# A change to a kernel

A Trainium2 kernel in Tile. Each change is traced through the code before it is run; then its result is given, and at the end why.

## The inputs

From the reference program:

~~~python
D_MODEL = 1024
BATCH = 1
SEQ = 256
DEPTH = 1
N_HEADS = 8
HEAD_DIM = D_MODEL // N_HEADS
ATTN_WIDTH = N_HEADS * HEAD_DIM
CONV_WIDTH = D_MODEL
CONV_KERNEL = 31
MOBA_BLOCK = 256
MOBA_TOPK = 3
Q_CHUNK = 64
D_FF = -(-8 * D_MODEL // (3 * 256)) * 256
EPS = 1e-6
IN_SPLITS = (CONV_WIDTH, CONV_WIDTH, ATTN_WIDTH, ATTN_WIDTH, ATTN_WIDTH, D_MODEL, D_MODEL)
IN_WIDTH = sum(IN_SPLITS)
kernel_name = 'hybrid_conformer_conv_moba_swiglu'
_first_inputs = setup_inputs
_narrow_inputs = setup_inputs
_drawn_inputs = setup_inputs
def setup_inputs(seed: int = 0) -> dict:
    key = jax.random.key(seed)
    ks = jax.random.split(key, 20)
    f32 = jnp.float32
    def nrm(k, shape, fan_in):
        return jax.random.normal(k, shape, f32) * (fan_in ** -0.5)
    def gain(k, shape):
        return 1.0 + 0.01 * jax.random.normal(k, shape, f32)
    def bias(k, shape):
        return 0.01 * jax.random.normal(k, shape, f32)
    return {
        'x': jax.random.normal(ks[0], (BATCH, SEQ, D_MODEL), f32),
        'norm1_g': gain(ks[1], (DEPTH, D_MODEL)),
        'w_in': nrm(ks[2], (DEPTH, D_MODEL, IN_WIDTH), D_MODEL),
        'dw_w': nrm(ks[3], (DEPTH, CONV_KERNEL, CONV_WIDTH), CONV_KERNEL),
        'dw_b': bias(ks[4], (DEPTH, CONV_WIDTH)),
        'conv_ln_g': gain(ks[5], (DEPTH, CONV_WIDTH)),
        'conv_ln_b': bias(ks[6], (DEPTH, CONV_WIDTH)),
        'w_conv_out': nrm(ks[7], (DEPTH, CONV_WIDTH, D_MODEL), CONV_WIDTH),
        'q_norm_g': gain(ks[8], (DEPTH, HEAD_DIM)),
        'k_norm_g': gain(ks[9], (DEPTH, HEAD_DIM)),
        'w_attn_out': nrm(ks[10], (DEPTH, ATTN_WIDTH, D_MODEL), ATTN_WIDTH),
        'w_out': nrm(ks[11], (DEPTH, D_MODEL, D_MODEL), D_MODEL),
        'norm2_g': gain(ks[12], (DEPTH, D_MODEL)),
        'w_ffn_gate': nrm(ks[13], (DEPTH, D_MODEL, D_FF), D_MODEL),
        'w_ffn_up': nrm(ks[14], (DEPTH, D_MODEL, D_FF), D_MODEL),
        'w_ffn_down': nrm(ks[15], (DEPTH, D_FF, D_MODEL), D_FF),
    }
def setup_inputs(seed=0):
    import zlib
    import numpy as np
    out = dict(_first_inputs(seed))
    spreads = {}
    factors = {'norm1_g': 8.0,
     'dw_b': 7.615,
     'conv_ln_g': 8.0,
     'conv_ln_b': 8.0,
     'q_norm_g': 8.0,
     'k_norm_g': 8.0,
     'norm2_g': 8.0}
    for name, (base, spread) in spreads.items():
        noise = np.random.default_rng([zlib.crc32(name.encode()), seed]).standard_normal(out[name].shape)
        drawn = base * np.exp(spread * noise) if base else spread * noise
        out[name] = __import__('jax').numpy.asarray(drawn.astype(out[name].dtype))
    for name, factor in factors.items():
        out[name] = (out[name] * factor).astype(out[name].dtype)
    return out
def setup_inputs(seed=0):
    out = dict(_narrow_inputs(seed))
    wider = {'dw_b': 4.81, 'conv_ln_g': 7.59, 'conv_ln_b': 7.52, 'norm2_g': 4.64}
    for name, times in wider.items():
        mean = out[name].mean()
        out[name] = (mean + times * (out[name] - mean)).astype(out[name].dtype)
    return out
def setup_inputs(seed=0):
    import zlib
    import numpy as np
    out = dict(_drawn_inputs(seed))
    spreads = {}
    factors = {}
    for name, (base, spread) in spreads.items():
        noise = np.random.default_rng([zlib.crc32(name.encode()), seed]).standard_normal(out[name].shape)
        drawn = base * np.exp(spread * noise) if base else spread * noise
        out[name] = __import__('jax').numpy.asarray(drawn.astype(out[name].dtype))
    for name, factor in factors.items():
        out[name] = (out[name] * factor).astype(out[name].dtype)
    return out
~~~

## The kernel

This version passes the check below. Lines that stand in the diff are not repeated here, as marked.

~~~python
from collections import defaultdict
from contextlib import ExitStack
import concourse.bass as bass
import concourse.tile as tile
from concourse import mybir
from concourse.masks import make_identity
from concourse._compat import with_exitstack
F32 = mybir.dt.float32
F32R = mybir.dt.float32r
BF16 = mybir.dt.bfloat16
AF = mybir.ActivationFunctionType
ALU = mybir.AluOpType
PSUM = bass.MemoryType.PSUM
P = 128
D = 1024
S = 256
T = S // P
H = 8
KC = 31
FF = 2816
KD = D // P
# ... lines 22 to 27 stand in the diff
C_DB, C_LG, C_LB, C_G2 = (KD * i for i in range(4))
# ... lines 29 to 85 stand in the diff
            at["dma"] += 1
    def on_pool(i):
        return POOL_FROM <= i < POOL_TO and i % POOL_EVERY == POOL_EVERY - 1
# ... lines 89 to 96 stand in the diff
                if i == 0:
                    split_x(part.start)
                nc.scalar.copy(hi[i][:, part, :], r[:, part, :])
                eng.tensor_sub(lo[i][:, part, :], r[:, part, :], hi[i][:, part, :].bitcast(F32))
            at["split"] += 1
    def pair(name):
        return (
# ... lines 104 to 133 stand in the diff
    nc.gpsimd.memset(mone, -1.0)
    dist = cst.tile([P, 3, P], F32, name="dist")
    for b, base in ((0, 0), (1, -P), (2, 0)):
        nc.gpsimd.iota(dist[:, b, :], pattern=[[1, P]], base=base, channel_multiplier=-1,
                       allow_small_or_imprecise_dtypes=True)
    for b in (0, 2):
        nc.gpsimd.affine_select(out=dist[:, b, :], in_=dist[:, b, :], compare_op=ALU.is_ge, fill=-BIG,
                                base=0, pattern=[[-1, P]], channel_multiplier=1)
# ... lines 142 to 183 stand in the diff
            load["turn"] += 1
            ch = live[load["turn"] % len(live)]
            conv_tap(ch)
# ... lines 187 to 231 stand in the diff
        for t in range(T):
            for j in range(2):
                nc.tensor.transpose(tr[:, t, j * P : (j + 1) * P], cacc[2 * p + j][:, t * P : (t + 1) * P], ident)
# ... lines 235 to 241 stand in the diff
            nc.vector.bn_aggr(mv[:, t, :], bst[:, t])
        rsqrt_mean(lr, mv[:, :, 1], 1, T)
        for t in range(T):
            nc.vector.tensor_scalar(yt[0][:, t, :], yt[0][:, t, :], mv[:, t, 0:1], lr[:, t : t + 1],
                                    op0=ALU.subtract, op1=ALU.mult)
    def norm_back(k2):
        if not yT:
            yT[0] = pair("y")
        yh, yl = yT[0]
        tr = bank(f"yb{k2}", 2, S)
        sl = sm.tile([P, 2, S], F32, tag="u", name=f"sl{k2}")
        for j in range(2):
            for t in range(T):
                nc.tensor.transpose(tr[:, j, t * P : (t + 1) * P],
                                    yt[0][:, t, (k2 + j) * P : (k2 + j + 1) * P], ident)
        for j in range(2):
            k = k2 + j
            nc.scalar.activation(sl[:, j, :], tr[:, j, :], AF.Silu, bias=prm[:, C_LB + k : C_LB + k + 1],
                                 scale=prm[:, C_LG + k : C_LG + k + 1])
        nc.scalar.copy(yh[:, k2 : k2 + 2, :], sl)
        nc.vector.tensor_sub(yl[:, k2 : k2 + 2, :], sl, yh[:, k2 : k2 + 2, :].bitcast(F32))
    vs = {}
    qk = {}
    def normed(name, b):
        def done(slot, acc):
            st = {}
            def squares(t):
                if t == 0:
# ... lines 270 to 283 stand in the diff
                o = qk[name, b]
                for h in range(4):
                    nc.scalar.activation(o[:, t, h * P : (h + 1) * P], acc[t][:, h * P : (h + 1) * P], AF.Copy,
                                         scale=st["m"][:, t, h : h + 1])
            late[slot + 1].append(lambda: squares(0))
            late[slot + 2].append(lambda: squares(1))
            late[slot + 2].append(root)
            late[slot + 3].append(lambda: scale(0))
            pre[slot + 4].append(lambda: scale(1))
        return done
    def v_done(b):
        def done(slot, acc):
# ... lines 296 to 306 stand in the diff
        vh = slice(h * P, (h + 1) * P)
        halves = ((0, slice(0, 1)), (1, slice(1, 3)))
        s = {}
        def turn():
            tq = bank(f"tq{h}", 4, P)
# ... lines 312 to 323 stand in the diff
            nc.tensor.matmul(s["sc"][:, 1:3, :], s["q"][:, P:], s["k"], start=True, stop=True)
            most()
        def most():
            s["nmx"] = sm.tile([P, T], F32, tag="nmx", name=f"nmx{h}")
            for t, b in halves:
                nc.vector.tensor_tensor_reduce(s["bias"][:, b, :], s["sc"][:, b, :], s["bias"][:, b, :], scale=-1.0,
# ... lines 330 to 336 stand in the diff
                                     accum_out=den[:, t : t + 1])
            nc.gpsimd.tensor_tensor(den, den, mone, op=ALU.pow)
        def divide():
            for t, b in halves:
                nc.scalar.activation(s["p"][:, b, :], s["p"][:, b, :], AF.Copy, scale=s["den"][:, t : t + 1])
        def turn_p():
# ... lines 343 to 349 stand in the diff
                aoT[0] = pair("ao")
            pv = bank(f"pv{h}", S)
            nc.tensor.matmul(pv, vs[0][:, 0, vh], s["pT"][:, 0:2, :], start=True, stop=False)
            nc.tensor.matmul(pv[:, P:], vs[0][:, 1, vh], s["pT"][:, 2, :], start=False, stop=True)
            nc.scalar.copy(aoT[0][0][:, h, :], pv)
            nc.vector.tensor_sub(aoT[0][1][:, h, :], pv, aoT[0][0][:, h, :].bitcast(F32))
        for i in (first, slot, slot + 4, slot + 5):
            busy[i] += 1
        pe_side[first] += 0.45
        pe_side[slot] += 0.65
        pe_side[slot + 4] += 0.35
        pe_side[slot + 5] += 0.65
        dve_side[slot] += 0.7
        dve_side[slot + 5] += 0.35
        jobs[first].append(turn)
        jobs[slot].append(score)
        pre[slot + 2].append(expo)
# ... lines 367 to 505 stand in the diff
    def between(i, part):
        if i == 0:
            load_x(part.start, part.stop)
            if part.stop == G:
                load_x(2, 4)
# ... lines 511 to 619 stand in the diff
    feed, args = {}, []
    for name, a in arrays.items():
# ... lines 622 to 629 stand in the diff
~~~

## The check

Each version is built for the chip and then run in the instruction-level simulator with its race detector on. The run must end, and the outputs must be finite and agree with the reference within bounds. A version can fail by a data race, a semaphore race, a deadlock, NaN or inf, wrong values, a read of memory that it has not written, or a refusal by the build. The simulator fills memory that was never written with NaN and refuses most reads of bytes that still belong to an earlier tile. Tile gives a tile its slot at its first write; tiles of one tag take their slots in the order in which the code first writes them, while other ready work may be reordered; a deadlock over slots is found when the kernel is built.

## Change 1, to the kernel above

~~~diff
--- before.py
+++ after.py
@@ -22,6 +22,7 @@
 KF = FF // P
 CW = 512
 G = 2
+U = 8
 EPS = 1e-6
 BIG = 1e30
 N_DW = KD * KC
@@ -29,57 +30,62 @@
 C_QG = 4 * KD
 C_KG = C_QG + 1
 C_DW = C_KG + 1
-N_PAR = C_DW + N_DW
+N_PAR = 384
 RAW_BUFS = 5
-POOL_FROM, POOL_TO = 12, 60
+POOL_FROM, POOL_TO = 10, 58
 POOL_EVERY = 2
-SPL_BUFS = 8
-AHEAD = 6
+SPL_BUFS = 7
+AHEAD = 5
+RAW_CONV = 3
+RAW_FF = 3
+N_FROM = 6
 HEAD_STEP = ((0, 3, 6, 9), (0, 3, 5, 7))
-SLOT = 2.6
-LOW_PART = 1.14
-TAP = 0.4
-TAP_ALONE = 0.53
+SLOT = 2.75
+LOW_PART = 1.28
+TAP = 0.39
+TAP_ALONE = 0.45
 LAG = 1.0
-REFILL = 2
 WARM = 8
 TABLE_SLOT = 57
-class Chunk:
-    def __init__(self, name, w, lhs, nk, done):
-        self.name, self.w, self.lhs, self.nk, self.done = name, w, lhs, nk, done
+class Rows:
+    def __init__(self, name, w, act, nk, done):
+        self.name, self.w, self.act, self.nk, self.done = name, w, act, nk, done
+        self.acc = None
+class Cols:
+    def __init__(self, name, w, act, nk, done):
+        self.name, self.w, self.act, self.nk, self.done = name, w, act, nk, done
         self.acc = None
 @with_exitstack
-def hybrid_block(ctx: ExitStack, tc: tile.TileContext, x, xT, par, w_in, w_co, w_ao, w_o, w_gu, w_dn, out):
+def hybrid_block(ctx: ExitStack, tc: tile.TileContext, xT, par, w_cv, w_qkv, w_g, w_co, w_ao, w_o, w_gu, w_dn, out):
     nc = tc.nc
-    cst = ctx.enter_context(tc.tile_pool(name="cst", bufs=1))
     wp = ctx.enter_context(tc.tile_pool(name="wp", bufs=1))
     t8 = ctx.enter_context(tc.tile_pool(name="t8", bufs=2))
+    cst = ctx.enter_context(tc.tile_pool(name="cst", bufs=1))
     sm = ctx.enter_context(tc.tile_pool(name="sm", bufs=2))
     ps = ctx.enter_context(tc.tile_pool(name="ps", bufs=1, space=PSUM))
     early = ctx.enter_context(ExitStack())
     ea = early.enter_context(tc.tile_pool(name="ea", bufs=1))
     ctx.enter_context(tc.manual_schedule())
     def bank(name, *shape):
-        return ps.tile([P, *shape], F32, tag="tr", bufs=2, name=name)
+        return ps.tile([P, *shape], F32, tag="tr", bufs=4, name=name)
     slots = []
     pre, jobs, post, late = (defaultdict(list) for _ in range(4))
     busy = defaultdict(int)
     pe_side, dve_side = defaultdict(float), defaultdict(float)
-    def add(*chunks):
-        n = chunks[0].nk // G
-        parts = [range(n)] if len(chunks) == 1 else [range(n // 2), range(n // 2, n)]
-        for part in parts:
-            for c in chunks:
-                slots.extend((c, g) for g in part)
+    def add(c):
+        n = c.nk // G if isinstance(c, Rows) else c.w.shape[0]
+        slots.extend((c, g) for g in range(n))
     raw, hi, lo = {}, {}, {}
     at = {"dma": 0, "split": 0}
+    def shape_of(i):
+        return (G, CW) if isinstance(slots[i][0], Rows) else (U, P)
     def parts(i):
-        return [slice(j, j + 1) for j in range(G)] if i < 3 else [slice(0, G)]
+        return [slice(j, j + 1) for j in range(G)] if i < 3 else [slice(None)]
     def stream_dma(upto):
         while at["dma"] < min(upto, len(slots)):
             i = at["dma"]
             c, g = slots[i]
-            raw[i] = wp.tile([P, G, CW], F32, tag="raw", bufs=RAW_BUFS, name=f"raw{i}")
+            raw[i] = wp.tile([P, *shape_of(i)], F32, tag="raw", bufs=RAW_BUFS, name=f"raw{i}")
             for part in parts(i):
                 nc.sync.dma_start(raw[i][:, part, :], c.w[g][:, part, :])
                 between(i, part)
@@ -89,8 +95,8 @@
     def stream_split(upto):
         while at["split"] < min(upto, len(slots)):
             i = at["split"]
-            hi[i] = wp.tile([P, G, CW], F32R, tag="whi", bufs=SPL_BUFS, name=f"whi{i}")
-            lo[i] = wp.tile([P, G, CW], F32R, tag="wlo", bufs=SPL_BUFS, name=f"wlo{i}")
+            hi[i] = wp.tile([P, *shape_of(i)], F32R, tag="whi", bufs=SPL_BUFS, name=f"whi{i}")
+            lo[i] = wp.tile([P, *shape_of(i)], F32R, tag="wlo", bufs=SPL_BUFS, name=f"wlo{i}")
             r = raw.pop(i)
             eng = nc.gpsimd if on_pool(i) else nc.vector
             for part in parts(i):
@@ -104,30 +110,41 @@
             t8.tile([P, KD, S], F32R, tag="t8h", name=name + "h"),
             t8.tile([P, KD, S], F32R, tag="t8l", name=name + "l"),
         )
-    def mm3(c, i, g, t, acc=None, cols=slice(0, CW), first=0, last=None):
-        xh, xl = c.lhs()
-        acc = c.acc[t] if acc is None else acc
-        last = c.nk - 1 if last is None else last
+    def mm_rows(c, i, g, t):
+        xh, xl = c.act()
         tok = slice(t * P, (t + 1) * P)
         for j in range(G):
             k = g * G + j
-            nc.tensor.matmul(acc, xh[:, k, tok], hi[i][:, j, cols], start=(k == first), stop=False)
-            nc.tensor.matmul(acc, xl[:, k, tok], hi[i][:, j, cols], start=False, stop=False)
-            nc.tensor.matmul(acc, xh[:, k, tok], lo[i][:, j, cols], start=False, stop=(k == last))
+            nc.tensor.matmul(c.acc[t], xh[:, k, tok], hi[i][:, j, :], start=(k == 0), stop=False)
+            nc.tensor.matmul(c.acc[t], xl[:, k, tok], hi[i][:, j, :], start=False, stop=False)
+            nc.tensor.matmul(c.acc[t], xh[:, k, tok], lo[i][:, j, :], start=False, stop=(k == c.nk - 1))
+    def mm_cols(c, i, g, units, slot):
+        xh, xl = c.act()
+        for u in units:
+            n, k = divmod(g * U + u, c.nk)
+            if k == 0:
+                c.acc = ps.tile([P, S], F32, tag="mm", bufs=4, name=f"{c.name}{n}")
+            nc.tensor.matmul(c.acc, hi[i][:, u, :], xh[:, k, :], start=(k == 0), stop=False)
+            nc.tensor.matmul(c.acc, hi[i][:, u, :], xl[:, k, :], start=False, stop=False)
+            nc.tensor.matmul(c.acc, lo[i][:, u, :], xh[:, k, :], start=False, stop=(k == c.nk - 1))
+            if k == c.nk - 1:
+                c.done(slot, n, c.acc)
     prm = cst.tile([P, N_PAR], F32, name="prm")
-    xt = ea.tile([P, KD, S + 1], F32, tag="vs", name="xt")
-    xs = cst.tile([P, T, D], F32, name="xs")
+    xt = cst.tile([P, KD, S], F32, name="xt")
+    g1 = cst.tile([P, KD], F32, name="g1")
     warm = cst.tile([P, CW], BF16, name="warm")
     nc.vector.memset(warm, 0.0)
     tiny = cst.tile([P, 1], F32, name="tiny")
     def load_table(func):
         nc.scalar.activation(tiny, warm[:, :1], func)
-    load_table(AF.Sigmoid)
+    load_table(AF.Tanh)
     wps = bank("wps", CW)
     for _ in range(WARM):
         nc.tensor.matmul(wps, warm[:, :P], warm, start=True, stop=True)
     ident = cst.tile([P, P], F32, name="ident")
     make_identity(nc, ident)
+    allone = cst.tile([P, P], F32, name="allone")
+    nc.gpsimd.memset(allone, 1.0)
     mhalf = cst.tile([P, 8], F32, name="mhalf")
     nc.gpsimd.memset(mhalf, -0.5)
     mone = cst.tile([P, T], F32, name="mone")
@@ -142,42 +159,86 @@
     def rsqrt_mean(o, ss, n, width):
         nc.gpsimd.tensor_scalar(o, ss, 1.0 / n, EPS, op0=ALU.mult, op1=ALU.add)
         nc.gpsimd.tensor_tensor(o, o, mhalf[:, :width], op=ALU.pow)
-    xg, aoT, yT, mT, hT = {}, {}, {}, {}, {}
+    xg, xn, aoT, yT, mT, hT, hn = {}, {}, {}, {}, {}, {}, {}
     rstd = cst.tile([P, T], F32, name="rstd")
-    rhalf = cst.tile([P, T], F32, name="rhalf")
-    rstd2 = cst.tile([P, T], F32, name="rstd2")
     gqs = cst.tile([P, 1], F32, name="gqs")
+    row = {}
     def r1(t):
         return rstd[:, t : t + 1]
-    cacc, ca = {}, {}
+    def row_norm(which, sq):
+        def sums():
+            ss = bank(f"ss{which}", T)
+            for t in range(T):
+                nc.tensor.matmul(ss[:, t : t + 1], sq[:, t * P : (t + 1) * P], allone[:, :1], start=True, stop=True)
+            nc.vector.tensor_scalar(rstd, ss, 1.0 / D, EPS, op0=ALU.mult, op1=ALU.add)
+            nc.gpsimd.tensor_tensor(rstd, rstd, mhalf[:, :T], op=ALU.pow)
+            row["d"] = sm.tile([P, S], F32, tag="diag", bufs=1, name=f"diag{which}")
+            for t in range(T):
+                nc.gpsimd.tensor_scalar_mul(row["d"][:, t * P : (t + 1) * P], ident, r1(t))
+        def spread():
+            rb = bank(f"rb{which}", S)
+            for t in range(T):
+                nc.tensor.matmul(rb[:, t * P : (t + 1) * P], allone, row["d"][:, t * P : (t + 1) * P],
+                                 start=True, stop=True)
+            row[which] = cst.tile([P, S], F32, tag="row", bufs=1, name=f"row{which}")
+            nc.scalar.copy(row[which], rb)
+        return sums, spread
+    def normalize(src, g, to, k2, which):
+        n = sm.tile([P, 2, S], F32, tag="u", name=f"n{which}{k2}")
+        ks = slice(k2, k2 + 2)
+        for j in range(2):
+            nc.vector.scalar_tensor_tensor(n[:, j, :], src[:, k2 + j, :], g(k2 + j), row[which],
+                                           op0=ALU.mult, op1=ALU.mult)
+        nc.scalar.copy(to[0][:, ks, :], n)
+        nc.vector.tensor_sub(to[1][:, ks, :], n, to[0][:, ks, :].bitcast(F32))
+    def g1_of(k):
+        return g1[:, k : k + 1]
+    def g2_of(k):
+        return prm[:, C_G2 + k : C_G2 + k + 1]
+    cin, cacc, th = {}, {}, {}
     yt = {}
     bst = sm.tile([P, T, 4, 6], F32, bufs=1, name="bst")
     mv = sm.tile([P, T, 2], F32, bufs=1, name="mv")
     lr = sm.tile([P, T], F32, bufs=1, name="lr")
-    chains = [{"j": None, "k": 0, "next": b} for b in range(2)]
+    chains = [{"j": None, "k": 0} for _ in range(2)]
+    ready, ended = [], set()
     load = {"pe": 0.0, "dve": 0.0, "turn": 0}
-    def clear(ch):
-        j = ch["next"]
-        cv = ch["cv"] = ps.tile([P, KC - 1 + S], F32, tag=f"cv{j % 2}", bufs=1, name=f"cv{j}")
-        nc.vector.memset(cv[:, : KC - 1], 0.0)
-    def refill(ch):
-        j, cv = ch["next"], ch["cv"]
-        for t in range(T):
-            nc.tensor.transpose(cv[:, KC - 1 + t * P : KC - 1 + (t + 1) * P],
-                                ca[j // 2][:, t, (j % 2) * P : (j % 2 + 1) * P], ident)
-        cacc[j] = ea.tile([P, S], F32, tag="cacc", bufs=4, name=f"cacc{j}")
-        ch["j"], ch["k"], ch["next"] = j, 0, j + 2
+    def conv_done(slot, n, acc):
+        j, up = divmod(n, 2)
+        scaled = j < RAW_CONV
+        def gate():
+            th[j] = sm.tile([P, S], F32, tag="e0", bufs=3, name=f"th{j}")
+            src = acc
+            if scaled:
+                src = sm.tile([P, S], F32, tag="e2", name=f"cg{j}")
+                nc.vector.tensor_mul(src, acc, row["x"])
+            nc.scalar.activation(th[j], src, AF.Tanh, scale=0.5)
+        def value():
+            src = acc
+            if scaled:
+                src = sm.tile([P, S], F32, tag="e2", name=f"cu{j}")
+                nc.vector.tensor_mul(src, acc, row["x"])
+            cin[j] = ea.tile([P, KC - 1 + S], F32, tag="cin", bufs=8, name=f"cin{j}")
+            nc.gpsimd.memset(cin[j][:, : KC - 1], 0.0)
+            nc.vector.scalar_tensor_tensor(cin[j][:, KC - 1 :], th[j], 1.0, src, op0=ALU.add, op1=ALU.mult)
+            ready.append(j)
+        (pre if not scaled else late)[slot + 1].append(value if up else gate)
+        dve_side[slot + 1] += (0.48 if up else 0.0) + (0.48 if scaled else 0.0)
     def conv_tap(ch):
         j, k = ch["j"], ch["k"]
         w = prm[:, C_DW + j * KC + k : C_DW + j * KC + k + 1]
-        src = ch["cv"][:, k : k + S]
+        src = cin[j][:, k : k + S]
         if k == 0:
+            cacc[j] = ea.tile([P, S], F32, tag="cacc", bufs=4, name=f"cacc{j}")
             nc.vector.tensor_scalar(cacc[j], src, w, prm[:, C_DB + j : C_DB + j + 1], op0=ALU.mult, op1=ALU.add)
         else:
             nc.vector.scalar_tensor_tensor(cacc[j], src, w, cacc[j], op0=ALU.mult, op1=ALU.add)
         ch["k"] += 1
     def run_taps(slot, until):
         while load["dve"] + TAP <= until:
+            for ch in chains:
+                if ch["j"] is None and ready:
+                    ch["j"], ch["k"] = ready.pop(0), 0
             live = [ch for ch in chains if ch["j"] is not None]
             if not live:
                 return
@@ -187,45 +248,20 @@
             load["dve"] += TAP if len(live) > 1 else TAP_ALONE
             if ch["k"] == KC:
                 j, ch["j"] = ch["j"], None
-                want_refill(slot, ch)
-                if j % 2:
-                    last = j == KD - 1
-                    at_ = slot + 3
+                ended.add(j)
+                if j ^ 1 in ended:
+                    last = len(ended) == KD
+                    at_ = slot + 2
                     while not last and busy[at_] > 1:
                         at_ += 1
                     busy[at_] += 1
-                    jobs[at_].append(lambda p=j // 2: norm_stats(p))
+                    jobs[at_].append(lambda p=j // 2, last=last: norm_stats(p, last))
                     pe_side[at_] += 0.45
                     dve_side[at_] += 0.7
                     if last:
                         for i in range(4):
                             (post if i % 2 else jobs)[at_ + 2 + i // 2].append(lambda i=i: norm_back(2 * i))
-    def want_refill(slot, ch):
-        j = ch["next"]
-        if j < KD and j // 2 in ca:
-            clear(ch)
-            slot += REFILL
-            post[slot].append(lambda: refill(ch))
-            pe_side[slot] += 0.25
-            dve_side[slot] += 0.1
-    def conv_done(p):
-        def done(slot, acc):
-            first = slot + (2 if p == 0 else 1)
-            def gate():
-                a = ea.tile([P, T, 256], F32, tag="ca", bufs=4, name=f"ca{p}")
-                for t in range(T):
-                    sg = sm.tile([P, 256], F32, tag="e0", name=f"csg{p}{t}")
-                    nc.scalar.activation(sg, acc[t][:, :256], AF.Sigmoid, scale=r1(t))
-                    nc.vector.scalar_tensor_tensor(a[:, t, :], acc[t][:, 256:], r1(t), sg, op0=ALU.mult, op1=ALU.mult)
-                ca[p] = a
-                for ch in chains:
-                    if ch["j"] is None and ch["next"] // 2 == p:
-                        clear(ch)
-                        (jobs[first + 2] if p == 0 else post[first]).append(lambda ch=ch: refill(ch))
-            pre[first].append(gate)
-            dve_side[first] += 0.8
-        return done
-    def norm_stats(p):
+    def norm_stats(p, last):
         if not yt:
             yt[0] = ea.tile([P, T, D], F32, tag="yt", name="yt")
         tr = bank(f"ytr{p}", T, 256)
@@ -235,7 +271,7 @@
         nc.scalar.copy(yt[0][:, :, p * 256 : (p + 1) * 256], tr)
         for t in range(T):
             nc.vector.bn_stats(bst[:, t, p, :], tr[:, t, :])
-        if p == KD // 2 - 1:
+        if last:
             norm_scale()
     def norm_scale():
         for t in range(T):
@@ -270,14 +306,12 @@
                     st["sq"] = sm.tile([P, T, 4], F32, tag="sq", name="sq")
                 sq = st["sq"]
                 for h in range(4):
-                    junk = sm.tile([P, P], F32, tag="junk", name="junk")
-                    nc.scalar.activation(junk, acc[t][:, h * P : (h + 1) * P], AF.Square, scale=r1(t),
+                    junk = ea.tile([P, P], F32, tag="junk", bufs=2, name="junk")
+                    nc.scalar.activation(junk, acc[t][:, h * P : (h + 1) * P], AF.Square,
                                          accum_out=sq[:, t, h : h + 1])
             def root():
                 m = st["m"] = sm.tile([P, T, 4], F32, tag="m", name="m")
                 rsqrt_mean(m.rearrange("p t h -> p (t h)"), st["sq"].rearrange("p t h -> p (t h)"), P, 8)
-                for t in range(T):
-                    nc.gpsimd.tensor_scalar_mul(m[:, t, :], m[:, t, :], r1(t))
             def scale(t):
                 if t == 0:
                     qk[name, b] = ea.tile([P, T, CW], F32, tag=name, name=f"{name}{b}")
@@ -296,11 +330,17 @@
             def evac(t):
                 if not vs:
                     vs[0] = ea.tile([P, T, D], F32, tag="vs", name="vs")
-                nc.scalar.activation(vs[0][:, t, b * CW : (b + 1) * CW], acc[t], AF.Copy, scale=r1(t))
-            late[slot + 1].append(lambda: evac(0))
-            late[slot + 2].append(lambda: evac(1))
+                nc.scalar.activation(vs[0][:, t, b * CW : (b + 1) * CW], acc[t], AF.Copy,
+                                     scale=1.0 if b else r1(t))
+            late[slot + 1 if b else N_FROM - 1].append(lambda: evac(0))
+            late[slot + 2 if b else N_FROM].append(lambda: evac(1))
+        return done
+    def k_done(b):
+        def done(slot, acc):
+            normed("k", b)(slot, acc)
             for i in range(4):
-                head(slot + 1 + i, slot + 2 + HEAD_STEP[b][i], 4 * b + i)
+                first = slot + 5 + i
+                head(first, first + 1 + (HEAD_STEP[b][i] - i), 4 * b + i)
         return done
     def head(first, slot, h):
         hs = slice((h % 4) * P, (h % 4 + 1) * P)
@@ -312,12 +352,12 @@
             for i, n in enumerate("qk"):
                 for t in range(T):
                     nc.tensor.transpose(tq[:, 2 * i + t, :], qk[n, h // 4][:, t, hs], ident)
-            s["q"] = sm.tile([P, S], F32, tag="qT", bufs=4, name=f"qT{h}")
-            s["k"] = sm.tile([P, S], F32, tag="kT", bufs=4, name=f"kT{h}")
+            s["q"] = ea.tile([P, S], F32, tag="qT", bufs=4, name=f"qT{h}")
+            s["k"] = ea.tile([P, S], F32, tag="kT", bufs=4, name=f"kT{h}")
             nc.scalar.activation(s["q"], tq[:, 0:2, :], AF.Copy, scale=gqs)
             nc.scalar.activation(s["k"], tq[:, 2:4, :], AF.Copy, scale=prm[:, C_KG : C_KG + 1])
         def score():
-            s["bias"] = sm.tile([P, 3, P], F32, tag="bias", name=f"bias{h}")
+            s["bias"] = ea.tile([P, 3, P], F32, tag="bias", bufs=2, name=f"bias{h}")
             nc.scalar.mul(s["bias"], dist, 2.0 ** (-8.0 * (h + 1) / H))
             s["sc"] = bank(f"sc{h}", 4, P)
             nc.tensor.matmul(s["sc"][:, 0, :], s["q"][:, :P], s["k"][:, :P], start=True, stop=True)
@@ -330,7 +370,7 @@
                                                scalar=3.0e38, op0=ALU.add, op1=ALU.min,
                                                accum_out=s["nmx"][:, t : t + 1])
         def expo():
-            p = s["p"] = sm.tile([P, 3, P], F32, tag="p", name=f"p{h}")
+            p = s["p"] = ea.tile([P, 3, P], F32, tag="p", bufs=2, name=f"p{h}")
             den = s["den"] = sm.tile([P, T], F32, tag="den", name=f"den{h}")
             for t, b in halves:
                 nc.scalar.activation(p[:, b, :], s["bias"][:, b, :], AF.Exp, bias=s["nmx"][:, t : t + 1], scale=-1.0,
@@ -343,7 +383,7 @@
             tp = bank(f"tp{h}", 4, P)
             for i in range(3):
                 nc.tensor.transpose(tp[:, i, :], s["p"][:, i, :], ident)
-            s["pT"] = sm.tile([P, 3, P], F32, tag="pT", name=f"pT{h}")
+            s["pT"] = ea.tile([P, 3, P], F32, tag="pT", bufs=2, name=f"pT{h}")
             nc.scalar.copy(s["pT"], tp[:, 0:3, :])
         def values():
             if not aoT:
@@ -367,139 +407,115 @@
         pre[slot + 3].append(divide)
         jobs[slot + 4].append(turn_p)
         jobs[slot + 5].append(values)
-    sgs = ea.tile([P, 2, T, D], F32, tag="sgs", name="sgs")
+    sgs = ea.tile([P, 2, KD, S], F32, tag="sgs", name="sgs")
     mg = sgs[:, 1]
-    def gate_done(i, b):
-        def done(slot, acc):
-            def evac():
-                for t in range(T):
-                    nc.scalar.activation(sgs[:, i, t, b * CW : (b + 1) * CW], acc[t], AF.Tanh,
-                                         scale=rhalf[:, t : t + 1])
-            pre[slot + 1].append(evac)
-        return done
-    def attn_done(b):
-        cols = slice(b * CW, (b + 1) * CW)
-        def done(slot, acc):
-            def evac():
-                for t in range(T):
-                    nc.vector.scalar_tensor_tensor(mg[:, t, cols], mg[:, t, cols], 1.0, acc[t],
-                                                   op0=ALU.add, op1=ALU.mult)
+    def gate_done(slot, n, acc):
+        i, j = divmod(n, KD)
+        pre[slot + 1].append(lambda: nc.scalar.activation(sgs[:, i, j, :], acc, AF.Tanh, scale=0.5))
+    def attn_done(slot, j, acc):
+        late[slot + 1].append(lambda: nc.vector.scalar_tensor_tensor(mg[:, j, :], mg[:, j, :], 1.0, acc,
+                                                                    op0=ALU.add, op1=ALU.mult))
+        dve_side[slot + 1] += 0.48
+    def merge_done(slot, j, acc):
+        def evac():
+            if not mT:
+                mT[0] = pair("m")
+            mh, ml = mT[0]
+            u = sm.tile([P, S], F32, tag="e1", name=f"u{j}")
+            nc.vector.scalar_tensor_tensor(u, sgs[:, 0, j, :], 1.0, acc, op0=ALU.add, op1=ALU.mult)
+            nc.vector.tensor_add(u, mg[:, j, :], u)
+            nc.scalar.activation(mh[:, j, :], u, AF.Copy, scale=0.5)
+            nc.vector.scalar_tensor_tensor(ml[:, j, :], u, 0.5, mh[:, j, :].bitcast(F32),
+                                           op0=ALU.mult, op1=ALU.subtract)
+        pre[slot + 1].append(evac)
+    s2 = cst.tile([P, S], F32, name="s2")
+    def out_done(slot, j, acc):
+        def evac():
+            if not hT:
+                hT[0] = pair("h")
+            hh, hl = hT[0]
+            nc.vector.tensor_add(xt[:, j, :], xt[:, j, :], acc)
+            nc.scalar.activation(hh[:, j, :], xt[:, j, :], AF.Copy, scale=g2_of(j))
+            nc.vector.scalar_tensor_tensor(hl[:, j, :], xt[:, j, :], g2_of(j), hh[:, j, :].bitcast(F32),
+                                           op0=ALU.mult, op1=ALU.subtract)
+        def squares():
+            sq = s2 if j == 0 else sm.tile([P, S], F32, tag="e2", name=f"hsq{j}")
+            nc.scalar.activation(sq, xt[:, j, :], AF.Square)
+            if j:
+                nc.vector.tensor_add(s2, s2, sq)
+        pre[slot + 1].append(evac)
+        pre[slot + 1].append(squares)
+        if j == KD - 1:
+            sums, spread = row_norm("h", s2)
+            post[slot + 1].append(sums)
+            post[slot + 2].append(spread)
+            hn[0] = None
+            for i in range(KD // 2):
+                late[slot + 3 + i].append(lambda i=i: norm_h(i))
+    def norm_h(i):
+        if hn[0] is None:
+            hn[0] = pair("hn")
+        normalize(xt, g2_of, hn[0], 2 * i, "h")
+    ff, fs = {}, {}
+    def ffn_done(slot, n, acc):
+        j, up = divmod(n, 2)
+        scaled = j < RAW_FF
+        def gate():
+            src = acc
+            if scaled:
+                src = sm.tile([P, S], F32, tag="e2", name=f"fg{j}")
+                nc.vector.tensor_mul(src, acc, row["h"])
+            fs[j] = sm.tile([P, S], F32, tag="e0", bufs=3, name=f"fs{j}")
+            nc.scalar.activation(fs[j], src, AF.Silu)
+        def value():
+            if not ff:
+                early.close()
+                late_pool = ctx.enter_context(tc.tile_pool(name="ff", bufs=1))
+                ff[0] = (late_pool.tile([P, KF, S], F32R, name="fh"), late_pool.tile([P, KF, S], F32R, name="fl"))
+            fh, fl = ff[0]
+            src = acc
+            if scaled:
+                src = sm.tile([P, S], F32, tag="e2", name=f"fu{j}")
+                nc.vector.tensor_mul(src, acc, row["h"])
+            f = sm.tile([P, S], F32, tag="e1", name=f"f{j}")
+            nc.vector.tensor_mul(f, src, fs[j])
+            nc.scalar.copy(fh[:, j, :], f)
+            nc.vector.tensor_sub(fl[:, j, :], f, fh[:, j, :].bitcast(F32))
+        step = 3 if scaled and j == 0 else 1
+        late[slot + step].append(value if up else gate)
+    def down_done(slot, j, acc):
+        def evac():
+            o = sm.tile([P, S], F32, tag="e2", name=f"o{j}")
+            nc.vector.tensor_add(o, acc, xt[:, j, :])
+            nc.sync.dma_start(out[j * P : (j + 1) * P, :], o)
+        if slot == len(slots) - 1:
+            ends.append(evac)
+        else:
             late[slot + 1].append(evac)
-        return done
-    def merge_done(b):
-        cols = slice(b * CW, (b + 1) * CW)
-        def done(slot, acc):
-            def evac():
-                for t in range(T):
-                    u = sm.tile([P, CW], F32, tag="u", name=f"u{b}{t}")
-                    nc.vector.scalar_tensor_tensor(u, sgs[:, 0, t, cols], 1.0, acc[t], op0=ALU.add, op1=ALU.mult)
-                    nc.vector.tensor_add(mg[:, t, cols], mg[:, t, cols], u)
-            def turn():
-                if not mT:
-                    mT[0] = pair("m")
-                mh, ml = mT[0]
-                for k2 in (4 * b, 4 * b + 2):
-                    tr = bank(f"mtr{k2}", 2, S)
-                    for j in range(2):
-                        for t in range(T):
-                            nc.tensor.transpose(tr[:, j, t * P : (t + 1) * P],
-                                                mg[:, t, (k2 + j) * P : (k2 + j + 1) * P], ident)
-                    nc.scalar.activation(mh[:, k2 : k2 + 2, :], tr, AF.Copy, scale=0.5)
-                    nc.vector.scalar_tensor_tensor(ml[:, k2 : k2 + 2, :], tr, 0.5, mh[:, k2 : k2 + 2, :].bitcast(F32),
-                                                   op0=ALU.mult, op1=ALU.subtract)
-            pre[slot + 1].append(evac)
-            jobs[slot + 2].append(turn)
-        return done
-    s2 = sm.tile([P, T, 2], F32, bufs=1, name="s2")
-    def out_done(b):
-        cols = slice(b * CW, (b + 1) * CW)
-        def done(slot, acc):
-            def evac():
-                for t in range(T):
-                    nc.vector.tensor_add(xs[:, t, cols], xs[:, t, cols], acc[t])
-            def turn():
-                if not hT:
-                    hT[0] = pair("h")
-                hh, hl = hT[0]
-                for k2 in (4 * b, 4 * b + 2):
-                    tr = bank(f"htr{k2}", 2, S)
-                    for j in range(2):
-                        for t in range(T):
-                            nc.tensor.transpose(tr[:, j, t * P : (t + 1) * P],
-                                                xs[:, t, (k2 + j) * P : (k2 + j + 1) * P], ident)
-                    for j in range(2):
-                        k = k2 + j
-                        g = prm[:, C_G2 + k : C_G2 + k + 1]
-                        nc.scalar.activation(hh[:, k, :], tr[:, j, :], AF.Copy, scale=g)
-                        nc.vector.scalar_tensor_tensor(hl[:, k, :], tr[:, j, :], g, hh[:, k, :].bitcast(F32),
-                                                       op0=ALU.mult, op1=ALU.subtract)
-            def squares():
-                for t in range(T):
-                    junk = sm.tile([P, CW], F32, tag="u", name="junk2")
-                    nc.scalar.activation(junk, xs[:, t, cols], AF.Square, accum_out=s2[:, t, b : b + 1])
-                if b:
-                    nc.vector.tensor_add(rstd2, s2[:, :, 0], s2[:, :, 1])
-                    rsqrt_mean(rstd2, rstd2, D, T)
-            pre[slot + 1].append(evac)
-            jobs[slot + 2].append(turn)
-            late[slot + 2].append(squares)
-        return done
-    ff = {}
-    def ffn_done(c):
-        def done(slot, acc):
-            f = {}
-            def gate():
-                for t in range(T):
-                    r = rstd2[:, t : t + 1]
-                    sg = sm.tile([P, 256], F32, tag="e0", name=f"fs{c}{t}")
-                    nc.scalar.activation(sg, acc[t][:, :256], AF.Silu, scale=r)
-                    f[t] = sm.tile([P, 256], F32, tag="e1", name=f"f{c}{t}")
-                    nc.vector.scalar_tensor_tensor(f[t], acc[t][:, 256:], r, sg, op0=ALU.mult, op1=ALU.mult)
-            def turn():
-                if not ff:
-                    early.close()
-                    late_pool = ctx.enter_context(tc.tile_pool(name="ff", bufs=1))
-                    ff[0] = (late_pool.tile([P, KF, S], F32R, name="fh"), late_pool.tile([P, KF, S], F32R, name="fl"))
-                fh, fl = ff[0]
-                k2 = slice(2 * c, 2 * c + 2)
-                tr = bank(f"ftr{c}", 2, S)
-                for j in range(2):
-                    for t in range(T):
-                        nc.tensor.transpose(tr[:, j, t * P : (t + 1) * P], f[t][:, j * P : (j + 1) * P], ident)
-                nc.scalar.copy(fh[:, k2, :], tr)
-                nc.vector.tensor_sub(fl[:, k2, :], tr, fh[:, k2, :].bitcast(F32))
-            pre[slot + 1].append(gate)
-            jobs[slot + 2].append(turn)
-        return done
-    def store(b, t, acc, cols=slice(0, CW)):
-        to = slice(b * CW + cols.start, b * CW + cols.stop)
-        o = sm.tile([P, cols.stop - cols.start], F32, tag="u", name=f"o{b}{t}{cols.start}")
-        nc.vector.tensor_add(o, acc, xs[:, t, to])
-        nc.sync.dma_start(out[t * P : (t + 1) * P, to], o)
-    def down_done(b):
-        def done(slot, acc):
-            if b == 0:
-                late[slot + 1].append(lambda: [store(b, t, acc[t]) for t in range(T)])
-        return done
-    for p in range(KD // 2):
-        add(Chunk(f"conv{p}", w_in[p], lambda: xg[0], KD, conv_done(p)))
-    for b in range(2):
-        add(Chunk(f"q{b}", w_in[4 + b], lambda: xg[0], KD, normed("q", b)))
-        add(Chunk(f"k{b}", w_in[6 + b], lambda: xg[0], KD, normed("k", b)))
-        add(Chunk(f"v{b}", w_in[8 + b], lambda: xg[0], KD, v_done(b)))
-    for i in range(2):
-        for b in range(2):
-            add(Chunk(f"g{i}{b}", w_in[10 + 2 * i + b], lambda: xg[0], KD, gate_done(i, b)))
-    for b in range(2):
-        add(Chunk(f"ao{b}", w_ao[b], lambda: aoT[0], KD, attn_done(b)))
-    add(*(Chunk(f"co{b}", w_co[b], lambda: yT[0], KD, merge_done(b)) for b in range(2)))
-    add(*(Chunk(f"wo{b}", w_o[b], lambda: mT[0], KD, out_done(b)) for b in range(2)))
-    ffn = [Chunk(f"gu{c}", w_gu[c], lambda: hT[0], KD, ffn_done(c)) for c in range(FF // 256)]
-    add(*ffn[:2])
-    for c in ffn[2:]:
-        add(c)
-    for b in range(2):
-        add(Chunk(f"dn{b}", w_dn[b], lambda: ff[0], KF, down_done(b)))
+    ends = []
+    def by_x(early_):
+        return lambda: xg[0] if early_ else xn[0]
+    def qkv(name, b, done):
+        add(Rows(f"{name}{b}", w_qkv[2 * "qkv".index(name) + b], by_x(name == "v" and b == 0), KD, done))
+    qkv("v", 0, v_done(0))
+    conv_slot = len(slots)
+    class Conv(Cols):
+        pass
+    conv = Conv("conv", w_cv, None, KD, conv_done)
+    add(conv)
+    qkv("q", 0, normed("q", 0))
+    qkv("k", 0, k_done(0))
+    qkv("q", 1, normed("q", 1))
+    qkv("k", 1, k_done(1))
+    qkv("v", 1, v_done(1))
+    add(Cols("g", w_g, by_x(False), KD, gate_done))
+    add(Cols("ao", w_ao, lambda: aoT[0], KD, attn_done))
+    add(Cols("co", w_co, lambda: yT[0], KD, merge_done))
+    add(Cols("wo", w_o, lambda: mT[0], KD, out_done))
+    gu = Cols("gu", w_gu, None, KD, ffn_done)
+    gu_slot = len(slots)
+    add(gu)
+    add(Cols("dn", w_dn, lambda: ff[0], KF, down_done))
     xg[0] = pair("xg")
     def load_x(k0, k1):
         nc.sync.dma_start(xt[:, k0:k1, :], xT[:, k0:k1, :])
@@ -511,109 +527,112 @@
         elif i < KD // 2 - 1 and part.stop == G:
             load_x(2 * i + 2, 2 * i + 4)
     def split_x(k):
-        g = xt[:, k, S:]
-        nc.scalar.activation(xg[0][0][:, k, :], xt[:, k, :S], AF.Copy, scale=g)
-        nc.vector.scalar_tensor_tensor(xg[0][1][:, k, :], xt[:, k, :S], g, xg[0][0][:, k, :].bitcast(F32),
+        nc.scalar.activation(xg[0][0][:, k, :], xt[:, k, :], AF.Copy, scale=g1_of(k))
+        nc.vector.scalar_tensor_tensor(xg[0][1][:, k, :], xt[:, k, :], g1_of(k), xg[0][0][:, k, :].bitcast(F32),
                                        op0=ALU.mult, op1=ALU.subtract)
+    nc.scalar.dma_start(g1, par[:, N_PAR : N_PAR + KD])
     stream_dma(AHEAD)
-    sq = ea.tile([P, 2, S], F32, tag="yt", name="sq0")
+    sq1 = ea.tile([P, 2, S], F32, tag="yt", name="sq1")
     def square(q):
         if q == 0:
-            nc.scalar.activation(sq, xt[:, :2, :S], AF.Square)
+            nc.scalar.activation(sq1, xt[:, :2, :], AF.Square)
             return
         s = sm.tile([P, 2, S], F32, tag="u", name=f"xsq{q}")
-        nc.scalar.activation(s, xt[:, 2 * q : 2 * q + 2, :S], AF.Square)
-        nc.gpsimd.tensor_add(sq, sq, s)
+        nc.scalar.activation(s, xt[:, 2 * q : 2 * q + 2, :], AF.Square)
+        nc.vector.tensor_add(sq1, sq1, s)
         if q == KD // 2 - 1:
-            nc.gpsimd.tensor_add(sq[:, 0, :], sq[:, 0, :], sq[:, 1, :])
-    for i in range(6):
+            nc.vector.tensor_add(sq1[:, 0, :], sq1[:, 0, :], sq1[:, 1, :])
+    for i in range(AHEAD):
         stream_split(i + 1)
         for k in (2 * i + 2, 2 * i + 3):
             if k < KD:
                 split_x(k)
-        if i >= 2:
-            square(i - 2)
-    ones = cst.tile([P, 1], F32, name="ones")
-    nc.gpsimd.memset(ones, 1.0)
-    def first_norm():
-        ss = bank("ss", T)
-        for t in range(T):
-            nc.tensor.matmul(ss[:, t : t + 1], sq[:, 0, t * P : (t + 1) * P], ones, start=True, stop=True)
-        nc.vector.tensor_scalar(rstd, ss, 1.0 / D, EPS, op0=ALU.mult, op1=ALU.add)
-        nc.gpsimd.tensor_tensor(rstd, rstd, mhalf[:, :T], op=ALU.pow)
-        nc.gpsimd.tensor_scalar_mul(rhalf, rstd, 0.5)
+        if i >= 1:
+            square(i - 1)
+    sums, spread = row_norm("x", sq1[:, 0, :])
+    post[2].append(sums)
+    jobs[4].append(spread)
+    def norm_x(i):
+        if not xn:
+            xn[0] = pair("xn")
+        normalize(xt, g1_of, xn[0], 2 * i, "x")
+    for i in range(KD // 2):
+        late[4 + i].append(lambda i=i: norm_x(i))
+    def halve():
+        nc.gpsimd.tensor_scalar_mul(prm[:, C_DW : C_DW + N_DW], prm[:, C_DW : C_DW + N_DW], 0.5)
         nc.gpsimd.tensor_scalar_mul(gqs, prm[:, C_QG : C_QG + 1], float(P) ** -0.5)
-    post[4].append(first_norm)
-    late[0].append(lambda: nc.scalar.dma_start(prm, par))
-    late[16].append(lambda: nc.scalar.dma_start(xs, x.rearrange("(t p) d -> p t d", p=P)))
+    late[0].append(lambda: nc.scalar.dma_start(prm, par[:, :N_PAR]))
+    late[3].append(halve)
     late[TABLE_SLOT].append(lambda: load_table(AF.Silu))
     n = len(slots)
-    tail = 3
-    split_k = KF - tail * G
     for slot, (c, g) in enumerate(slots):
+        if c is conv:
+            c.act = by_x((slot - conv_slot) // 2 < RAW_CONV)
+        elif c is gu:
+            c.act = (lambda: hT[0]) if (slot - gu_slot) // 2 < RAW_FF else (lambda: hn[0])
         for job in pre.pop(slot, ()):
             job()
-        if g == 0:
+        rows = isinstance(c, Rows)
+        if rows and g == 0:
             c.acc = [ps.tile([P, CW], F32, tag="mm", bufs=4, name=f"{c.name}_{t}") for t in range(T)]
-        if slot < n - tail:
-            mm3(c, slot, g, 0)
+        if rows:
+            mm_rows(c, slot, g, 0)
+        else:
+            mm_cols(c, slot, g, range(U // 2), slot)
         stream_dma(slot + AHEAD + RAW_BUFS)
         stream_split(slot + AHEAD)
         for job in jobs.pop(slot, ()):
             job()
-        if slot < n - tail:
-            mm3(c, slot, g, 1, last=split_k - 1 if c is slots[-1][0] else None)
-            if slot == n - tail - 1:
-                nc.vector.tensor_add(xs[:, 1, D - CW :], xs[:, 1, D - CW :], c.acc[1])
-            for job in post.pop(slot, ()):
-                job()
-        elif slot == n - 1:
-            for i in range(tail):
-                mm3(c, n - tail + i, g - tail + 1 + i, 0)
-            store(1, 0, c.acc[0])
-            for part in range(2):
-                cols = slice(part * CW // 2, (part + 1) * CW // 2)
-                end = bank(f"end{part}", CW // 2)
-                for i in range(tail):
-                    mm3(c, n - tail + i, g - tail + 1 + i, 1, end, cols, first=split_k)
-                store(1, 1, end, cols)
+        if rows:
+            mm_rows(c, slot, g, 1)
+        else:
+            mm_cols(c, slot, g, range(U // 2, U), slot)
+        for job in post.pop(slot, ()):
+            job()
         load["pe"] += SLOT + pe_side.get(slot, 0.0)
-        load["dve"] = max(load["dve"], load["pe"] - SLOT) + (0.0 if on_pool(slot + AHEAD) else LOW_PART) + dve_side.get(slot, 0.0)
+        load["dve"] = (max(load["dve"], load["pe"] - SLOT) + (0.0 if on_pool(slot + AHEAD) else LOW_PART)
+                       + dve_side.get(slot, 0.0))
         for job in late.pop(slot, ()):
             job()
         run_taps(slot, load["pe"] + LAG)
-        if g == c.nk // G - 1:
+        if rows and g == c.nk // G - 1:
             c.done(slot, c.acc)
+    for job in ends:
+        job()
     assert not (pre or jobs or post or late)
 def kernel(**inputs):
     import numpy as np
     import concourse.bacc as bacc
     from concourse.bass_utils import run_bass_kernel_spmd
+    def rows(w):
+        k, n = w.shape
+        return w.reshape(k // (G * P), G, P, n // CW, CW).transpose(3, 0, 2, 1, 4)
     def cols(w):
         k, n = w.shape
-        return w.reshape(k // (G * P), G, P, n // CW, CW).transpose(3, 0, 2, 1, 4)
+        w = w.reshape(k // P, P, n // P, P).transpose(2, 0, 1, 3)
+        return w.reshape(-1, U, P, P).transpose(0, 2, 1, 3)
+    def twos(a, b):
+        k, n = a.shape
+        return np.stack([a.reshape(k, n // P, P), b.reshape(k, n // P, P)], axis=2).reshape(k, 2 * n)
     def vec(v):
         return v.reshape(-1, P).T
     i = {name: np.asarray(a) for name, a in inputs.items()}
-    x = i["x"].reshape(S, D)
-    gate, up = i["w_ffn_gate"][0], i["w_ffn_up"][0]
-    gu = np.stack([gate.reshape(D, FF // 256, 256), up.reshape(D, FF // 256, 256)], axis=2).reshape(D, 2 * FF)
     dw = i["dw_w"][0].reshape(KC, KD, P).transpose(2, 1, 0).reshape(P, N_DW)
     par = np.concatenate([vec(i[n][0]) for n in (
         "dw_b", "conv_ln_g", "conv_ln_b", "norm2_g", "q_norm_g", "k_norm_g")] + [dw], axis=1)
+    par = np.concatenate([par, np.zeros((P, N_PAR - par.shape[1]), par.dtype), vec(i["norm1_g"][0])], axis=1)
     w_in = i["w_in"][0]
-    cu, cg = (w_in[:, j * D : (j + 1) * D].reshape(D, KD // 2, 256) for j in range(2))
-    conv = np.stack([cg, cu], axis=2).reshape(D, 2 * D)
-    w_in = np.concatenate([conv, w_in[:, 2 * D :]], axis=1)
+    cu, cg, q, k, v, gc, ga = (w_in[:, j * D : (j + 1) * D] for j in range(7))
     arrays = {
-        "x": x,
-        "xT": np.concatenate([x.T, i["norm1_g"].reshape(D, 1)], axis=1).reshape(KD, P, S + 1).transpose(1, 0, 2),
+        "xT": i["x"].reshape(S, D).T.reshape(KD, P, S).transpose(1, 0, 2),
         "par": par,
-        "w_in": cols(w_in),
+        "w_cv": cols(twos(cg, cu)),
+        "w_qkv": rows(np.concatenate([q, k, v], axis=1)),
+        "w_g": cols(np.concatenate([gc, ga], axis=1)),
         "w_co": cols(i["w_conv_out"][0]),
         "w_ao": cols(i["w_attn_out"][0]),
         "w_o": cols(i["w_out"][0]),
-        "w_gu": cols(gu),
+        "w_gu": cols(twos(i["w_ffn_gate"][0], i["w_ffn_up"][0])),
         "w_dn": cols(i["w_ffn_down"][0]),
     }
     nc = bacc.Bacc("TRN2", target_bir_lowering=False, num_devices=1)
@@ -622,8 +641,8 @@
         a = np.ascontiguousarray(a)
         feed[f"in_{name}"] = a
         args.append(nc.dram_tensor(f"in_{name}", a.shape, mybir.dt.from_np(a.dtype), kind="ExternalInput").ap())
-    o = nc.dram_tensor("out_0", (S, D), F32, kind="ExternalOutput").ap()
+    o = nc.dram_tensor("out_0", (D, S), F32, kind="ExternalOutput").ap()
     with tile.TileContext(nc) as tc:
         hybrid_block(tc, *args, o)
     r = run_bass_kernel_spmd(nc, [feed], core_ids=[0])
-    return r.results[0]["out_0"].reshape(1, S, D)
+    return np.ascontiguousarray(r.results[0]["out_0"].T).reshape(1, S, D)
~~~

### Trace

1. Hunks in order.
   - Constants: N_PAR 384, AHEAD 5, SPL_BUFS 7, pool range 10–58.
   - `Chunk` becomes `Rows` (tokens on partitions) and `Cols` (features on partitions, units of `[P,P]`).
   - Tag "tr" goes from 2 to 4 banks, tags cv0/cv1 go, "mm" stays at 4.
   - `xt` moves to cst; `xs` goes; g1, allone, row, diag, s2 and cin appear.
   - Conv input comes from SBUF `cin`; the rows/columns normalisation is new.
   - Heads hang on `k_done`, with some tiles moved from sm to ea.
   - Gates, merge, out, ffn and down are transposed; output is `(D, S)`.
   - The tail split is removed and the host packing rewritten.

2. Slot map: v0 0–3, conv 4–19, q0 20–23, k0 24–27, q1 28–31, k1 32–35, v1 36–39, g 40–55, ao 56–63, co 64–71, wo 72–79, gu 80–123 (44), dn 124–145 (8·22/8 = 22). PSUM: "tr" 4 + "mm" 4 = 8 banks, exactly the total.

3. SBUF in bytes.
   - wp: 5·4096 + 14·4096 = 77824. t8: 4·8192 = 32768.
   - cst: 1536+8192+32+1024+4+512+512+32+8+1536+8+4+1024+1024 = 15448.
   - sm: u 4096, bst/mv/lr 216, e0 3072, e1 2048, e2 2048, diag 1024, small 160 = 12664.
   - ea: vs 8192, junk 1024, q and k 8192, qT and kT 8192, bias/p/pT 9216, sgs 16384, yt 8192, cin 8·1144 = 9152, cacc 4096 = 72640.
   - The sum is 211344. The Trainium skill's SBUF page gives about 208 KiB usable, so about 1,500 remain. Rounding small tiles to 32 bytes costs a few hundred, so it fits narrowly. `ff` takes 45056 after `early.close()`.

4. Packing. `cols` gives `[group, P, U, P]` with groups running over (n, k), matching `divmod(g * U + u, c.nk)`. For dn, unit 22 is n=1, k=0 at g=2, u=6; unit 175 is n=7, k=21. `c.acc` carries over slots. `start=(k == 0)` opens each group in its own bank, so no other group's bits are cleared.

5. Start. `split_x` covers k 0,1 through slot 0's parts and 2–7 for i = 0..2; `square` covers q 0..3 for i = 1..4. `sums` at post[2] reads finished sq1. Its two `start=True` matmuls in one bank write different columns once each; a clear removes bits, not data. `allone` times diag gives rstd per token in every row. `row["x"]` exists from jobs[4]; its first readers are late[4] and late[5].

6. Does anyone read xn early? `norm_x` runs in late[4..7]; conv switches at j=3, slot 10. Raw conv accumulators are scaled by `row["x"]`, v0 by `r1(t)`, v1 by 1.0. `cin` is (tanh+1)·value, twice the gated value, and `halve` in late[3] halves the taps before the first tap in late[6]. The gqs write remains there.

7. "mm" slots. v0 holds two until late[5] and late[6]. Conv takes two at 4 and 5; conv2 at 6 and conv3 at 7 get the banks of v0_0 and conv0, both last read in late[5]. q0 ends in pre[27], before q1 at 28; k0 in pre[31], before k1 at 32; q1 in pre[35], before v1 at 36. gu 80–83 fill four; late[83] frees slots 80 and 82 before slot 84.

8. Tag "q" has one buffer. q1's `scale(0)` is late[34] (done at slot 31), but head 3's `turn`, at first = 27+5+3 = 35, still reads q0 in jobs[35]. Is that a cycle? ScalarE stalls at late[34] until those transposes. TensorE needs hi/lo[35], split at slot 30; k1's accumulators, allocated at 32; and a "tr" bank. The tr order is tq0, sc0, tq1, tq2, tq3 (perhaps one ytr among them), and tq0 and sc0 are drained in slots 32–33. None of that needs a ScalarE instruction after the stall. TensorE runs on, q0 is released, ScalarE resumes: a stall without a cycle.
   Can the builder place such a write? `stream_dma(slot + AHEAD + RAW_BUFS)` precedes `stream_split(slot + AHEAD)`: six raw tiles stand on five buffers, so a first write ahead of the older tile's last read already occurs, with the reader free to proceed on another engine.

9. t8 pairs: xg, xn, ao, y, m, h, hn over two slots each. ao starts at values(38), after xg's last read at slot 9. m in pre[65] follows ao's last read at 63, h in pre[73] follows y at 71, hn in late[82] follows m at 79. y needs xn, read until slot 55, and must be complete by slot 64, so the tap pace matters.

10. Taps. Slots 6, 7, 8 give 6, 2, 5, so 13 of 248. The rest need about 92 µs with the lone tail. From slot 9 to 50: 42·2.75 = 115.5, plus PE sides 16.5, less 21·1.28 = 26.88, less DVE sides 13.64, gives 91.5; slot 51 adds 1.8. The last chain ends near slot 51, norm_stats at 53, `norm_back` at 55 and 56. y is therefore ready long before 64.
    At jobs[55] the yh write waits for xn's reads in the second half of slot 55. Those matmuls need hi[55], split at slot 50, and an accumulator already open; nothing from the stalled ScalarE or VectorE. If the end were slot 50, slot 55's accumulator reuses a bank drained by pre[52], so it also proceeds.

11. cacc, 4 buffers. Pair 0 ends near slot 20 with norm_stats at 22; j4 starts near 29. Pair 1 ends near 32 with norm_stats at 34 (`busy[34]` is 1); j6 starts near 38. Pair 2 ends near 42 and lands at 45. No fifth write precedes the release it needs.

12. Head tiles. qT7 at 43 can take the buffer of qT4, scored at 41; p7 in pre[50] needs p5, turned at 48. Heads 4–7 read v1 columns from slot 46, written in late[40] and late[41].

13. Ffn and end. Gate j=0 waits three slots, to late[83], after `spread` at post[81]. hn is complete at late[85]; gu uses it from slot 86. The last ffn value is late[124]; dn reads k=21 first at slot 126. The last down column goes through `ends`. `early.close()` at late[84] comes after sgs's last read at pre[72].

14. Weighing. Arithmetic, shapes and first writes agree. The riskiest accesses are q1's write at late[34] against head 3's read, and yh against xn at slot 55; both are closed because TensorE's inputs come from splits five slots earlier, and neither forms a cycle. The roughly 1.5 KB of SBUF margin is the other doubt. The forecast is a pass.

Verdict before the run: it passes the check (chance of passing: 77 in 100).

### Result

The version passed the check. It also gave the right result on a Trainium2 chip.

## Why change 1 passed

A near version deadlocked:

~~~text
DeadlockException: Deadlock detected!
Tile cin5_769 (needed by I-770, InstMemset from kernel.py::222) is waiting for a slot of tag 'cin' of pool 'ea' (bufs=5); all of that tag's slots are held by cin0_407, cin1_492, cin2_571, cin3_615, cin4_692.
Tile raw25_785 (needed by I-786, InstDMACopy from kernel.py::90) is waiting for a slot of tag 'raw' of pool 'wp' (bufs=5); all of that tag's slots are held by raw20_594, raw21_631, raw22_670, raw23_708, raw24_747.
If the tiles on a line above must be live at the same time, raise bufs= for their tag or give some of them another tag.
  line 645, in kernel: with tile.TileContext(nc) as tc:
~~~

From that version to this one:

~~~diff
--- before.py
+++ after.py
@@ -219,5 +219,5 @@
                 src = sm.tile([P, S], F32, tag="e2", name=f"cu{j}")
                 nc.vector.tensor_mul(src, acc, row["x"])
-            cin[j] = ea.tile([P, KC - 1 + S], F32, tag="cin", bufs=5, name=f"cin{j}")
+            cin[j] = ea.tile([P, KC - 1 + S], F32, tag="cin", bufs=8, name=f"cin{j}")
             nc.gpsimd.memset(cin[j][:, : KC - 1], 0.0)
             nc.vector.scalar_tensor_tensor(cin[j][:, KC - 1 :], th[j], 1.0, src, op0=ALU.add, op1=ALU.mult)
@@ -486,5 +486,5 @@
     def down_done(slot, j, acc):
         def evac():
-            o = sm.tile([P, S], F32, tag="o", name=f"o{j}")
+            o = sm.tile([P, S], F32, tag="e2", name=f"o{j}")
             nc.vector.tensor_add(o, acc, xt[:, j, :])
             nc.sync.dma_start(out[j * P : (j + 1) * P, :], o)
@@ -506,7 +506,7 @@
     qkv("q", 0, normed("q", 0))
     qkv("k", 0, k_done(0))
-    qkv("v", 1, v_done(1))
     qkv("q", 1, normed("q", 1))
     qkv("k", 1, k_done(1))
+    qkv("v", 1, v_done(1))
     add(Cols("g", w_g, by_x(False), KD, gate_done))
     add(Cols("ao", w_ao, lambda: aoT[0], KD, attn_done))
~~~

The tag 'cin' is where slots could most easily run out. `cin[j]` is first written in `value`, once for each j from 0 to 7. With `bufs=8` every tile has its own slot, so no write waits for another channel's taps.

The near version had `bufs=5`, and its message names that tag: cin5 waits while cin0 to cin4 hold the slots. Conv occupies slots 4 to 19, so cin5 is written in `pre[16]`. By the load arithmetic 43 taps have then been issued, 25 of cin0's 31. The rest stand later in the VectorE order than the `scalar_tensor_tensor` that fills cin5, which needs the same slot as the waiting memset. VectorE therefore cannot reach the taps that release cin0.

The raw25 line is likely a consequence: raw20 is split at slot 16 on VectorE, behind the same instruction.

Space may explain the tag change in `down_done`. The byte total with eight buffers is 211344; a separate tag "o" of 2048 more would give 213392, above the roughly 212992 the Trainium skill gives as usable. That combination is not run.

The deciding rule is that a slot is taken at first write, as the checker states, and held until the tile's last access, here its last tap; the message shows cin0 to cin4 still holding theirs.

The trace in hindsight. Steps 8, 10 and 14 place the splits one slot too early: slots 0 to 4 are split before the loop, and `stream_split(slot + AHEAD)` then splits up to slot + 4, so hi[35] is split at slot 31 and hi[55] at slot 51, four slots ahead and not five. Their conclusions stand. Step 1 lists s2 as new, but the diff replaces an earlier s2. Step 8 came nearest to deciding the case: it traced a write waiting on an earlier tile's readers and found that TensorE could still reach them. That test was not put to 'cin', the tag that deadlocked nearby. Step 3 counted its eight buffers as bytes, and step 11 counted cacc, but no step notes that eight tiles on eight buffers can never wait. The tap counts 6, 2, 5, the 91.5 and the 211344 all recount. No step rested on left-out lines; the tap pace in steps 10 and 11 is an estimate, and it runs early. Step 10 leaves out the VectorE time lost where `load["pe"] - SLOT` is the larger term. Carried through slot by slot, the load arithmetic ends pair 0 at slot 21 with norm_stats at 23, starts j4 and j6 at slots 30 and 40, and ends the last chain at slot 52, with norm_stats at 54 and `norm_back` at 56 and 57. The yh write then comes after xn's last read in slot 55, and the cacc conclusion of step 11 still holds. The build settles the space doubt of step 3 and the slot doubts of steps 8 and 10 for the checker; the chip run gave the right result.

To carry over. When a manually ordered kernel keeps a producer's outputs in a tagged SBUF pool for slow consumers, count how many tiles are first written before the first one's last reader is issued, and check whether a write beyond `bufs` precedes that reader on the same engine.
